# A change to a kernel

A Trainium2 kernel in raw Bass. Each change is traced through the code before it is run; then its result is given, and at the end why.

## The inputs

From the reference program:

~~~python
D_MODEL = 2048
BATCH = 1
SEQ = 256
DEPTH = 1
GRID_W = 64
CTX_LEN = 256
EPS = 1e-6
RWKV_HEADS = 16
RWKV_HEAD = 64
RWKV_DIM = RWKV_HEADS * RWKV_HEAD
DECAY_LORA = 96
AAA_LORA = 96
GATE_LORA = 256
N_DIR = 2
DECAY_SCALE = math.exp(-0.5)
LNX_EPS = 64e-5
MLA_HEADS = 16
Q_LORA = 512
KV_LORA = 512
QK_NOPE = 128
QK_ROPE = 64
V_HEAD = 128
ROPE_THETA = 10000.0
ATTN_SCALE = (QK_NOPE + QK_ROPE) ** -0.5
Q_BLOCK = 128
D_FF = 5632
CONV_W = 3
N_BRANCH = 2
RWKV_IN = 3 * RWKV_DIM + N_DIR * DECAY_LORA + N_DIR * AAA_LORA + GATE_LORA
MLA_IN = Q_LORA + KV_LORA + QK_ROPE
GATE_IN = N_BRANCH * D_MODEL
D_IN = RWKV_IN + MLA_IN + GATE_IN
RWKV_SPLITS = [RWKV_DIM, 2 * RWKV_DIM, 3 * RWKV_DIM,
               3 * RWKV_DIM + N_DIR * DECAY_LORA,
               3 * RWKV_DIM + N_DIR * (DECAY_LORA + AAA_LORA)]
DEPTH_2 = 2
D_MIX = D_MODEL
SSD_WIDTH = D_MIX // 2
SSD_HEAD_DIM = 64
SSD_HEADS = SSD_WIDTH // SSD_HEAD_DIM
SSD_GROUPS = 2
SSD_STATE = 128
SSD_CONV = 4
def setup_inputs(seed=0):
    out = dict(first_inputs(seed))
    for name, value in second_inputs(seed + 1).items():
        if name != "x":
            out[name + "_2"] = value
    return out
def setup_inputs(seed=0):
    import zlib
    import numpy as np
    out = dict(_drawn_inputs(seed))
    spreads = {}
    factors = {'norm_mix_pre': 4.386,
     'norm_mix_post': 7.419,
     'norm_ffn_pre': 6.316,
     'norm_ffn_post': 8.0,
     'rwkv_k_k': 6.653,
     'rwkv_k_a': 5.606,
     'rwkv_lnx_w': 8.0,
     'rwkv_lnx_b': 7.663,
     'mla_q_norm': 8.0,
     'mla_kv_norm': 8.0,
     'gate_b': 8.0,
     'ffn_conv_b': 8.0,
     'norm_w_2': 3.899,
     'ssd_conv_b_2': 4.838,
     'ssd_norm_w_2': 6.78,
     'cfm_conv_b_2': 8.0,
     'cfm_ln_w_2': 8.0,
     'cfm_ln_b_2': 8.0,
     'att_q_norm_w_2': 8.0,
     'att_k_norm_w_2': 8.0,
     'att_lambda_q1_2': 8.0,
     'att_lambda_k1_2': 8.0,
     'att_lambda_q2_2': 5.026,
     'att_lambda_k2_2': 3.764,
     'att_subln_w_2': 8.0,
     'ssd_d_2': 64.0}
    for name, (base, spread) in spreads.items():
        noise = np.random.default_rng([zlib.crc32(name.encode()), seed]).standard_normal(out[name].shape)
        drawn = base * np.exp(spread * noise) if base else spread * noise
        out[name] = __import__('jax').numpy.asarray(drawn.astype(out[name].dtype))
    for name, factor in factors.items():
        out[name] = (out[name] * factor).astype(out[name].dtype)
    return out
~~~

## The kernel

This version passes the check below. Parts that the changes do not touch are left out, as marked.

~~~python
import math
from contextlib import ExitStack, contextmanager
import numpy as np
import concourse.bass as bass
from concourse import mybir
F32 = mybir.dt.float32
ACT = mybir.ActivationFunctionType
ALU = mybir.AluOpType
AX = mybir.AxisListType.X
P = 128
T = 256
D = 2048
DC = D // P
EPS = 1e-6
R_DIM, R_HEADS, R_HEAD = 1024, 16, 64
RC = R_DIM // P
DLORA, GLORA = 96, 256
# ... lines 18 to 20 left out
ATTN_SCALE = (NOPE + ROPE) ** -0.5
FF = 5632
FB = FF // 512
FC = FF // P
DEPTH_2 = 2
S_HEADS, S_STATE = 16, 128
CFM_K = 31
A_HEADS = 4
SLOTS = 4
GATE_EARLY = 28
WK = 4
# ... lines 32 to 44 left out
def _pack_weights(a):
# ... lines 46 to 68 left out
    for l in range(DEPTH_2):
# ... lines 70 to 74 left out
        out += [(_chunk_tiles if n in MIX_SEVEN else _tiles)(w) for n, w in enumerate(blocks)] + [_tiles(a['w_out_2'][l])[OUT2_ORDER]]
    return np.concatenate(out, 0)
def _chunk_tiles(w):
# ... lines 78 to 84 stand in the diff
    out = []
    for n in range(0, DC, 2):
# ... lines 87 to 99 left out
def _pack_front(a):
# ... lines 101 to 105 left out
    first = _tiles(w[:, R_DIM:R_DIM + 512])
    second = _tiles(np.concatenate([w[:, o + 4 * DLORA:r_in], kpe, kpe], 1))
    return np.stack([first, second], 1).reshape(8, P, TILE)
POOL_CHUNKS = (0,)
# ... lines 110 to 118 left out
    at, out = 0, {}
# ... lines 120 to 205 left out
        self.sem, self.count, self.turn = sem, {}, {}
# ... lines 207 to 212 left out
    def up(self, eng, by=1):
        key = ('inc', id(eng))
        self.count[key] = self.count.get(key, 0) + by
        return by
    def now(self, eng):
        return self._value(('inc', id(eng)))
    def due(self, eng, by=1):
        key = ('wait', id(eng))
        self.count[key] = self.count.get(key, 0) + by
        return self._value(key)
# ... lines 223 to 225 left out
        before = {}
# ... lines 227 to 238 left out
def build_program(nc, A, out):
    ctx = ExitStack()
    with ctx:
# ... lines 242 to 247 left out
        small = ctx.enter_context(nc.sbuf_tensor("small", [P, 64], F32))
        arena = ctx.enter_context(nc.sbuf_tensor("arena", [P, ARENA], F32))
        ps = ctx.enter_context(nc.psum_tensor("ps", [P, 8, 512], F32))
        A = {**A, **{k: nc.dram_tensor(k, [P, DC * T], F32, kind="Internal").ap() for k in ("keep_h", "keep_o")},
# ... lines 252 to 254 left out
        V, S, G, M = nc.vector, nc.scalar, nc.gpsimd, nc.tensor
# ... lines 256 to 266 left out
        def C(name, *dims):
            at, n = CON[name]
            v = con[:, at:at + n]
            if len(dims) < 2:
                return v
            names = "abcde"[:len(dims)]
            return v.rearrange(f"p ({' '.join(names)}) -> p {' '.join(names)}",
                               **{x: d for x, d in zip(names, dims)})
# ... lines 275 to 281 left out
        dve_step, act_step, pool_step = line("dve_step"), line("act_step"), line("pool_step")
# ... lines 283 to 333 left out
        def column_block(pe, b, half, ktiles, moving, subs=((0, 128), (128, 128), (256, 128), (384, 128)), extra=None,
# ... lines 335 to 338 left out
            for kt in range(ktiles):
# ... lines 340 to 342 left out
                for s, sub in enumerate(subs):
# ... lines 344 to 347 left out
                    for k in range(WK):
                        kc = kt * WK + k
# ... lines 350 to 365 left out
        def rms(X, chunks, width, feats, sq, rstd, bank=0):
# ... lines 367 to 400 left out
        TMP = 24576
# ... lines 402 to 413 left out
        def load_small(a):
            first = 2 * P + 2
# ... lines 416 to 432 left out
        both = lambda kc: hh[:, :, kc, :]
        lat = lambda kc: hL[:, kc, :]
        def front_pe(p):
# ... lines 436 to 454 left out
            def piece(j, n):
# ... lines 456 to 460 left out
                for k in range(WK):
                    kc = 4 * j + k
# ... lines 463 to 477 left out
            def block(g, left):
                def some(n):
                    for _ in range(min(n, len(left))):
                        piece(*left.pop(0))
                for kt in range(4):
                    ada_tile(g, kt)
                    if kt != 2:
                        some(1)
                if g == 0:
                    norm_sum(1)
                fold(g)
                if g == 0:
                    norm_sum(0)
                some(1)
                return left
# ... lines 493 to 527 left out
        def front_dve(v):
# ... lines 529 to 563 left out
            def columns(g, at):
                v.wait_ge(col_mm.sem, g + 1)
                bias = K('b_ada', at, 4).unsqueeze(2).to_broadcast([P, 4, 2])
# ... lines 567 to 595 left out
        def shift(eng, step, X, parts, segs, mu, tmp):
            E = eng
# ... lines 598 to 617 left out
        LATE, LATE_SLOTS = 64, 4
        LATE_AT, LOADS_AT = (8, 24, 44), (4, 18, 38)
        late = view(TMP, LATE_SLOTS, WK, 512)
        part = view(TMP + 10240, LATE // 4, 512)
# ... lines 622 to 1034 left out
        HF = 4
# ... lines 1036 to 1548 left out
            def turned(n):
                for k in range(2):
                    for x in range(2):
                        a.wait_ge(ev['t_mm'], 4 * n + 2 * k + x + 1)
                        S.copy(tok[:, k, x], ps[:, 6 - 2 * k + x, :]).then_inc(ev['tok_in'], 1)
# ... lines 1554 to 1935 left out
                p.wait_ge(po['centred'].sem, 1)
# ... lines 1937 to 1989 left out
            a.wait_ge(po['centred'].sem, 1)
# ... lines 1991 to 1996 left out
            S.activation(rs16, rs16, ACT.Sqrt).then_inc(po['root'].sem, 1)
# ... lines 1998 to 2005 left out
            def first_products(half):
                full[half] += 1
                a.wait_ge(bm.full[half].sem, full[half])
                S.copy(first_of[:, half], banks_of(half)[:, :, 0, 0]).then_inc(first_in.sem, 1)
# ... lines 2010 to 2032 left out
            V.scalar_tensor_tensor(as4(yc), all4(0), -1.0 / R_HEAD, as4(y_acc), ALU.mult, ALU.add).then_inc(po['centred'].sem, 1)
# ... lines 2034 to 2039 left out
            v.wait_ge(po['root'].sem, 1)
            V.reciprocal(rs16, rs16).then_inc(po['inv_in'].sem, 1)
            v.wait_ge(po['rs_mm'].sem, 1)
            v.wait_ge(po['centred'].sem, 1)
# ... lines 2044 to 2114 left out
        def out_pe(p, ktiles, moving, before, second=None, squares=4):
            for b in range(4):
                column_block(p, bw, b % 2, ktiles, moving, before=before if b == 0 else (),
                             extra=second if b == 1 else None)
# ... lines 2119 to 2131 left out
                    .then_inc(nb["sq"].sem, nb["sq"].up(a))
# ... lines 2133 to 2135 left out
            S.activation(rsx, rsx, ACT.Sqrt).then_inc(nb["root"].sem, nb["root"].up(a))
# ... lines 2137 to 2168 left out
                S.activation(sq4[:, g], xT[:, 4 * g:4 * g + 4], ACT.Square).then_inc(nb["sq"].sem, nb["sq"].up(a))
        def wout_pe(p):
            p.wait_ge(bm.free[0].sem, bm.free[0].due(p))
            out_pe(p, 4, lambda kc: yb[:, kc, :], [lambda: p.wait_ge(yb_in.sem, yb_in.due(p))] * 4,
                   second=lambda: p.wait_ge(bm.free[1].sem, bm.free[1].due(p)))
# ... lines 2174 to 2180 left out
            ins.then_inc(nb["xs"].sem, nb["xs"].up(a))
# ... lines 2182 to 2215 left out
        def pair_pe(p, half):
# ... lines 2217 to 2219 left out
            def product(o, w, x):
                for k in range(HD):
                    mm = M.matmul(o, w[:, k], x(k), start=(k == 0), stop=(k == HD - 1))
                    if k == 0:
                        first = mm
# ... lines 2225 to 2266 left out
        def down_pe(p):
            def product(bank, b, w, x):
                n = DOWN_BATCHES[b][1] - DOWN_BATCHES[b][0]
                for k in range(n):
                    mm = M.matmul(ps[:, bank, 0:P], w[:, k], x(k), start=(b == 0 and k == 0), stop=(b == 2 and k == n - 1))
                    if k == 0:
                        first = mm
# ... lines 2274 to 2324 left out
            S.activation(rsx, rsx, ACT.Sqrt).then_inc(nb["root"].sem, nb["root"].up(a))
# ... lines 2326 to 2335 left out
        def down_sums(v, g):
# ... lines 2337 to 2340 left out
            first, second = ((ff_first[0] + 2 * g + x) % SLOTS for x in range(2))
# ... lines 2342 to 2352 left out
        def down_quarters(v, n):
            q = dq[:, n % 2].rearrange("p c (h t) -> p (c h) t", h=2)
            two = lambda x: x.unsqueeze(1).to_broadcast([P, 2, P])
            if n > 1:
# ... lines 2357 to 2360 left out
                if n == DOWN_PAIRS - 1:
                    v.sem_inc(d_acc.sem, 1)
# ... lines 2363 to 2384 left out
        def ffn_act(a):
            x_squares(a)
            wait(a, "var")
            S.activation(rs2, rs2, ACT.Sqrt).then_inc(nb["root"].sem, nb["root"].up(a))
            def gelus(i):
                a.wait_ge(conv_ready.sem, conv_ready.due(a))
                for s in range(4):
                    ins = S.activation(ge[:, s], cv[:, s], ACT.Gelu_apprx_tanh,
                                       bias=K('conv_b', 0, FC)[:, bass.ds(i * 4 + s, 1)])
                ins.then_inc(gelu_ready.sem, gelu_ready.up(a))
            def first_product(half):
                a.wait_ge(bf.full[half].sem, bf.full[half].due(a))
                S.copy(p1[:, half], ps[:, 4 * half, 0:P]).then_inc(p1_in.sem, p1_in.up(a))
# ... lines 2398 to 2412 left out
        def ffn_dve(v):
            for h in range(2):
                v.sem_inc(bf.free[h].sem, bf.free[h].up(v))
            add_to_x(v)
            for b in range(4):
                wait(v, "sq")
# ... lines 2419 to 2421 left out
            v.sem_inc(nb["ff_acc"].sem, nb["ff_acc"].up(v))
            variance(v, rs2, ps[:, 7, 0:T])
            def step(ins, ready=dve_step):
                ins.then_inc(ready.sem, ready.up(v))
                v.wait_ge(ready.sem, ready.now(v))
            def taps(i):
                tap = lambda j: K('conv_w', j * FC, FC)[:, bass.ds(i * 4, 4)].unsqueeze(2).to_broadcast([P, 4, T])
                V.tensor_tensor(cv[:], u[:], tap(1), ALU.mult).then_inc(dve_step.sem, dve_step.up(v))
                step(V.tensor_tensor(ct[:], u[:], tap(0), ALU.mult))
                step(V.tensor_tensor(cv[:, :, 1:T], cv[:, :, 1:T], ct[:, :, 0:T - 1], ALU.add))
                step(V.tensor_tensor(ct[:], u[:], tap(2), ALU.mult))
                step(V.tensor_tensor(cv[:, :, 0:T - 1], cv[:, :, 0:T - 1], ct[:, :, 1:T], ALU.add), conv_ready)
# ... lines 2434 to 2436 left out
            def whole(dst, half):
                shift = ps[:, 4 * half:4 * half + 4, T:T + 1].to_broadcast([P, 4, T])
                v.wait_ge(bf.full[half].sem, bf.full[half].due(v))
# ... lines 2440 to 2499 left out
        def K2(l, name, i=0, n=1):
            at = COL2[name][0]
            return col2[:, l, at + i:at + i + n]
        hB, yv = view(4096, DC, T), view(4096, DC, T)
        pj = view(8192, 48, T)
        qk = pj[:, 20:28]
        xc = view(20480, 12, T)
        cu, cc = view(23552, 4, T), view(24576, 4, T)
        vT = view(25600, 2, 512)
        xdt = view(26624, 2, S_HEADS, 64)
        zdt, adt, dtv, av, acs = (view(28672 + 32 * n, 2, S_HEADS) for n in range(5))
        ea, lamv = view(28832, S_HEADS), view(28848, 8)
        cbm = view(28928, 2, 384)
        dd, dm = view(29696, 2, 384), view(30464, 2, 384)
        sqa = view(31232, 8, T)
        ys, sqs = view(33280, 8, T), view(35328, 8, T)
        cx, csq = view(33280, 4, T), view(34304, 4, T)
        ctap, mean_c, rs_c = view(35328, T), view(35584, T), view(35840, T)
# ... lines 2518 to 2522 left out
        N = {n: again(f"b2_{n}") for n in (
            "dt_mm z_in lnd dt_in a_in v_mm xs_mm cb_mm "
            "conv silu glu_s glu taps taps_pool ea "
            "bc_mm diff dec dmul y_mm y_out v_in xs_in").split()}
        hX = view(16384, DC, T)
        def norm2_pe(p):
            wait(p, "acc")
            for c in range(4):
                mm = M.matmul(ps[:, 4, 0:T], C('ones'), sq4[:, 0, c], start=(c == 0), stop=(c == 3))
            mm.then_inc(nb["sum"].sem, nb["sum"].up(p))
# ... lines 2533 to 2539 stand in the diff
                    ins = S.activation(hX[:, c], xT[:, c], ACT.Copy, scale=K2(l, 'norm', c))
                ins.then_inc(nb["hx"].sem, nb["hx"].up(a))
                S.activation(sq4[:, g], xT[:, 4 * g:4 * g + 4], ACT.Square).then_inc(nb["sq"].sem, nb["sq"].up(a))
            wait(a, "var")
            S.activation(rsx, rsx, ACT.Sqrt).then_inc(nb["root"].sem, nb["root"].up(a))
# ... lines 2545 to 2548 left out
        def norm2_dve(v, l):
            if l == 0:
                wait(v, "sq", 3)
                square_sums(v, 1, 2)
            wait(v, "sq")
            square_sums(v, 3)
            v.sem_inc(nb["acc"].sem, nb["acc"].up(v))
# ... lines 2556 to 2560 left out
        at = {n: again(f"att_{n}") for n in (
            "sq ms_in root normed lam_in s_mm s_max s_exp w_in t_mm t_in o_mm o_in osq om_mm om_in oroot").split()}
        mb = Banks("mix", again)
        def drained_by(l, n):
            return 1 + (2 * l + (n - 1) // 2 if n % 2 else 3 * l + n // 2 + 1)
        MPAIRS = 2 * len(MIX_SEVEN)
        m_full, m_quarters, m_sums, m_p1, m_rows, m_small = (again(f"mix7_{n}") for n in (
            "full quarters sums p1 rows small").split())
        M_T = [view(at, HD, P) for at in (26624, 27648, 28928, 29952)]
        M_S = [[view(at + 1024 * i, HD, P) for i in range(4)] for at in (36096,)] +\
            [[view(at, HD, P) for at in (40192, 41216, 42240, 25600)]]
# ... lines 2572 to 2578 stand in the diff
                slot = take_tile(p)
                at_tile.append((slot, filled[slot].count['wait', id(p)]))
                return quadrants(slot)
            def product(o, w, x):
                for n in range(HD):
                    mm = M.matmul(o, w[:, n], x(n), start=(n == 0), stop=(n == HD - 1))
                    if n == 0:
                        first = mm
                return first, mm
# ... lines 2588 to 2591 left out
            product(X[:, 0:P], A11, lambda n: hB[:, n, 0:P])[0].then_inc(slot_left.sem, slot_left.up(p))
# ... lines 2593 to 2597 left out
            p.wait_ge(m_sums.sem, MPAIRS * l + k + 1)
# ... lines 2599 to 2601 left out
            product(X[:, 3 * P:4 * P], S4, lambda n: hB[:, HD + n, P:T])[1].then_inc(m_full.sem, 1)
# ... lines 2603 to 2613 left out
        def mix_sums(v, l, k):
            for slot, value in pair_tiles[l, k]:
                v.wait_ge(filled[slot].sem, value)
            (A11, A12), (A21, A22) = (quadrants(slot) for slot, _ in pair_tiles[l, k])
            S1, S2, S3, S4 = M_S[pair_half(k)]
            V.tensor_tensor(S1, A21, A22, ALU.add).then_inc(dve_step.sem, dve_step.up(v))
            V.tensor_tensor(S3, A11, A21, ALU.subtract).then_inc(dve_step.sem, dve_step.up(v))
            v.wait_ge(dve_step.sem, dve_step.now(v))
            V.tensor_tensor(S2, S1, A11, ALU.subtract).then_inc(dve_step.sem, dve_step.up(v))
            v.wait_ge(dve_step.sem, dve_step.now(v))
            V.tensor_tensor(S4, A12, S2, ALU.subtract).then_inc(m_sums.sem, 1)
        def mix_quarters(v, l, k):
            h = pair_half(k)
            c = 4 * MIX_SEVEN[k // 2] + 2 * (k % 2)
            q = pj[:, c:c + 2].rearrange("p c (h t) -> p (c h) t", h=2)
            two = lambda x: x.unsqueeze(1).to_broadcast([P, 2, P])
            bank = lambda n: ps[:, 4 * h + n, 0:4 * P].rearrange("p (n t) -> p n t", n=4)
            v.wait_ge(m_p1.sem, MPAIRS * l + k + 1)
            V.tensor_tensor(q[:, 0:4:3], two(m_first[:, h]), bank(0)[:, 1:3], ALU.add).then_inc(dve_step.sem, dve_step.up(v))
            v.wait_ge(dve_step.sem, dve_step.now(v))
            V.tensor_tensor(q[:, 1:3], two(q[:, 3]), bank(1)[:, 0:2], ALU.add).then_inc(dve_step.sem, dve_step.up(v))
            v.wait_ge(dve_step.sem, dve_step.now(v))
            V.tensor_tensor(q[:, 3], q[:, 2], bank(1)[:, 0], ALU.add).then_inc(dve_step.sem, dve_step.up(v))
            v.wait_ge(dve_step.sem, dve_step.now(v))
            V.tensor_tensor(q[:, 1:3], q[:, 1:3], ps[:, 4 * h:4 * h + 2, 3 * P:4 * P], ALU.add).then_inc(m_quarters.sem, 1)
            v.wait_ge(m_quarters.sem, MPAIRS * l + k + 1)
        XORD = [8, 9, 10, 11] + list(range(8))
        def scan_sums(p, h):
            if h >= 4:
                p.wait_ge(N['diff'].sem, N['diff'].due(p))
            M.matmul(ps[:, (h + 2) % 4, 0:T], av[:, 0, h:h + 1].to_broadcast([P, P]), C('upto', 2, T)[:, 0], start=True, stop=False)
            M.matmul(ps[:, (h + 2) % 4, P:T], av[:, 1, h:h + 1].to_broadcast([P, P]), C('upto', 2, T)[:, 1, P:T],
                     start=False, stop=True).then_inc(N['bc_mm'].sem, N['bc_mm'].up(p))
        def scan_diff(v, h):
            v.wait_ge(N['bc_mm'].sem, N['bc_mm'].due(v))
            V.tensor_scalar(dd[:, h % 2, 0:T], ps[:, (h + 2) % 4, 0:T], acs[:, 0, h:h + 1], 0.0, ALU.subtract, ALU.min)\
                .then_inc(dve_step.sem, dve_step.up(v))
            V.tensor_scalar(dd[:, h % 2, T:T + P], ps[:, (h + 2) % 4, P:T], acs[:, 1, h:h + 1], 0.0, ALU.subtract, ALU.min)\
                .then_inc(N['diff'].sem, N['diff'].up(v))
# ... lines 2653 to 2676 stand in the diff
            def chunkwise(bank, matrix, src, ready):
# ... lines 2678 to 2695 stand in the diff
                hx()
            column_block(p, mb, 0, 4, lambda kc: hX[:, kc, :],
                         before=([hx, hx, hx_sum, hx], [lambda: wait(p, "hx", 3), hx_sum, lambda: None, lambda: None])[l])
            wait(p, "hb", 4)
            for tau in range(2):
                for k in range(DC):
# ... lines 2702 to 2719 stand in the diff
            seven(11, lambda: chunkwise(6, 'rot_att', qk[:, 4:8], at['normed']))
            p.wait_ge(m_small.sem, 6 * l + 5)
            for tau in range(2):
                for c in range(4):
                    mm = M.transpose(ps[:, 2 + tau, c * P:(c + 1) * P], pj[:, 28 + c, tau * P:(tau + 1) * P], C('ident'))
            mm.then_inc(N['v_mm'].sem, N['v_mm'].up(p))
            p.wait_ge(N['silu'].sem, N['silu'].due(p, 12))
            def xs(tau, bank):
                for c in range(8):
                    mm = M.transpose(ps[:, bank + c // 4, (c % 4) * P:(c % 4 + 1) * P],
                                     xc[:, c, tau * P:(tau + 1) * P], C('ident'))
                mm.then_inc(N['xs_mm'].sem, N['xs_mm'].up(p))
            p.wait_ge(m_quarters.sem, MPAIRS * l + 13)
            xs(0, 0)
            p.wait_ge(m_quarters.sem, MPAIRS * l + 14)
            p.wait_ge(m_small.sem, 6 * l + 6)
            for g in range(2):
                M.matmul(ps[:, 4 + g, 0:T], xc[:, 8 + g, 0:P], xc[:, 10 + g], start=True, stop=True)
                mm = M.matmul(ps[:, 4 + g, T:T + P], xc[:, 8 + g, P:T], xc[:, 10 + g, P:T], start=True, stop=True)
            mm.then_inc(N['cb_mm'].sem, N['cb_mm'].up(p))
            p.wait_ge(N['v_in'].sem, N['v_in'].due(p))
            scan_sums(p, 0)
# ... lines 2742 to 2756 stand in the diff
                    S.copy(m_first[:, pair_half(k)], ps[:, 4 * pair_half(k), 0:P]).then_inc(m_p1.sem, 1)
            def small_in(dst, bank):
                src = ps[:, bank, 0:T] if len(dst.shape) == 2 else\
                    ps[:, bank:bank + 2, :].rearrange("p b (c t) -> p b c t", c=2)
                to = dst if len(dst.shape) == 2 else dst.rearrange("p (b c) t -> p b c t", c=2)
                S.copy(to, src).then_inc(m_small.sem, 1)
            def projected(n):
                a.wait_ge(m_quarters.sem, MPAIRS * l + 2 * MIX_SEVEN.index(n) + 2)
            def root(line_in, x, line_out):
                a.wait_ge(line_in.sem, line_in.due(a))
                S.activation(x, x, ACT.Sqrt).then_inc(line_out.sem, line_out.up(a))
# ... lines 2768 to 2774 stand in the diff
            S.activation(ea, K2(l, 'a_log', 0, 16), ACT.Exp).then_inc(N['ea'].sem, N['ea'].up(a))
            S.activation(adt[:], adt[:], ACT.Ln, bias=1.0).then_inc(N['lnd'].sem, N['lnd'].up(a))
# ... lines 2777 to 2807 stand in the diff
            for c in range(4):
# ... lines 2809 to 2822 stand in the diff
            silu(44, 4)
        def cfm_taps(eng, step, E, l, chunks):
            for c in chunks:
                E.tensor_scalar(cc[:, c], cu[:, c], K2(l, 'c_conv_w', 4 * (CFM_K - 1) + c),
                                               K2(l, 'c_conv_b', c), ALU.mult, ALU.add)\
                    .then_inc(step.sem, step.up(eng))
                eng.wait_ge(step.sem, step.now(eng))
            for j in range(1, CFM_K):
                for c in chunks:
                    if E is G:
                        E.tensor_scalar(ctap[:, j:T], cu[:, c, 0:T - j],
                                                       K2(l, 'c_conv_w', 4 * (CFM_K - 1 - j) + c), None, ALU.mult)\
                            .then_inc(step.sem, step.up(eng))
                        eng.wait_ge(step.sem, step.now(eng))
                        E.tensor_tensor(cc[:, c, j:T], cc[:, c, j:T], ctap[:, j:T], ALU.add)\
                            .then_inc(step.sem, step.up(eng))
                        eng.wait_ge(step.sem, step.now(eng))
                        continue
                    E.scalar_tensor_tensor(cc[:, c, j:T], cu[:, c, 0:T - j],
                                                          K2(l, 'c_conv_w', 4 * (CFM_K - 1 - j) + c), cc[:, c, j:T],
                                                          ALU.mult, ALU.add)\
                        .then_inc(step.sem, step.up(eng))
                    eng.wait_ge(step.sem, step.now(eng))
        def mix_pool(g, l):
            g.wait_ge(N['glu_s'].sem, N['glu_s'].due(g))
            G.tensor_tensor(cu[:], pj[:, 0:4], pj[:, 4:8], ALU.mult).then_inc(N['glu'].sem, N['glu'].up(g))
            g.wait_ge(N['glu'].sem, N['glu'].now(g))
            cfm_taps(g, pool_step, G, l, POOL_CHUNKS)
            g.sem_inc(N['taps_pool'].sem, N['taps_pool'].up(g))
        def mix_dve(v, l):
            lam4 = K2(l, 'lam', 0, 4).rearrange("p (a b) -> p a b", b=2)
            V.tensor_tensor(lamv[:, 0:2].unsqueeze(2), lam4[:, :, 0:1], lam4[:, :, 1:2], ALU.mult)\
                .then_inc(at['lam_in'].sem, at['lam_in'].up(v))
# ... lines 2856 to 2862 stand in the diff
            v.wait_ge(N['dt_mm'].sem, N['dt_mm'].due(v))
            bias = over(K2(l, 'dt_b', 0, 16), 2, S_HEADS)
            V.tensor_tensor(zdt[:], ps[:, 7, 0:32].rearrange("p (a b) -> p a b", a=2), bias, ALU.add)\
# ... lines 2866 to 2871 left out
            v.sem_inc(N['z_in'].sem, N['z_in'].up(v))
            mix_sums(v, l, 1)
# ... lines 2874 to 2876 left out
                .then_inc(dve_step.sem, dve_step.up(v))
            v.wait_ge(dve_step.sem, dve_step.now(v))
# ... lines 2879 to 2913 stand in the diff
                V.reciprocal(m, m).then_inc(dve_step.sem, dve_step.up(v))
                v.wait_ge(dve_step.sem, dve_step.now(v))
                V.scalar_tensor_tensor(x, x, K2(l, ('kn_w', 'qn_w')[half]), m, ALU.mult, ALU.mult)\
                    .then_inc(at['normed'].sem, at['normed'].up(v))
                v.wait_ge(at['normed'].sem, at['normed'].now(v))
            def layer_normed():
                small(9)
# ... lines 2921 to 2923 left out
                v.wait_ge(lx['root'].sem, lx['root'].due(v))
# ... lines 2925 to 2928 left out
            def turned(half):
                x, m = qk[:, 4 * half:4 * half + 4], sqa[:, 4 * half:4 * half + 4]
                small(10 + half)
                V.tensor_tensor(m, m, over(C('sin_att'), 4, T), ALU.mult).then_inc(dve_step.sem, dve_step.up(v))
                V.tensor_tensor(x, x, over(C('cos_att'), 4, T), ALU.mult).then_inc(dve_step.sem, dve_step.up(v))
# ... lines 2934 to 2944 stand in the diff
                if k in work:
                    work[k]()
            def steps_times_x(tau, bank):
                v.wait_ge(N['xs_mm'].sem, N['xs_mm'].due(v))
                V.tensor_tensor(
                    xdt[:, tau].rearrange("p (b h) k -> p b h k", b=2),
                    ps[:, bank:bank + 2, :].rearrange("p b (h k) -> p b h k", h=8),
                    dtv[:, tau].rearrange("p (b h) -> p b h", b=2).unsqueeze(3).to_broadcast([P, 2, 8, 64]), ALU.mult)\
                    .then_inc(dve_step.sem, dve_step.up(v))
                v.wait_ge(dve_step.sem, dve_step.now(v))
            steps_times_x(0, 0)
            v.sem_inc(N['xs_in'].sem, N['xs_in'].up(v))
            v.wait_ge(N['cb_mm'].sem, N['cb_mm'].due(v))
            for g in range(2):
                V.tensor_tensor(cbm[:, g, 0:T], ps[:, 4 + g, 0:T], C('upto', 2, T)[:, 0], ALU.mult)\
                    .then_inc(dve_step.sem, dve_step.up(v))
                V.tensor_tensor(cbm[:, g, T:T + P], ps[:, 4 + g, T:T + P], C('upto', 2, T)[:, 1, P:T], ALU.mult)\
                    .then_inc(dve_step.sem, dve_step.up(v))
                v.wait_ge(dve_step.sem, dve_step.now(v))
            scan_diff(v, 0)
            scan_diff(v, 1)
            steps_times_x(1, 6)
        def ssd_pe(p):
            p.wait_ge(N['xs_in'].sem, N['xs_in'].due(p))
# ... lines 2969 to 2985 left out
        def piece_copies(a, l, *js):
            for j in js:
                a.wait_ge(piece_done.sem, 2 * OUT2_PIECES * l + j + 1)
                dst = piece_sum[j // 2][:, 2 * (j % 2):2 * (j % 2) + 2].rearrange("p c t -> p (c t)")
                S.copy(dst, ps[:, PIECE_BANK[j], :]).then_inc(piece_in2.sem, 1)
        rms_s = rms(ys, 8, T, 1024, sqs, rs_s, bank=7)
        def ssd_act(a, l):
            for h in range(S_HEADS):
                a.wait_ge(N['diff'].sem, N['diff'].due(a))
                S.activation(dd[:, h % 2], dd[:, h % 2], ACT.Exp).then_inc(N['dec'].sem, N['dec'].up(a))
# ... lines 2996 to 2998 left out
        def ssd_dve(v, l):
# ... lines 3000 to 3012 left out
            V.tensor_tensor(yv[:, 8:12], cx[:], pj[:, 40:44], ALU.mult).then_inc(dve_step.sem, dve_step.up(v))
            v.wait_ge(dve_step.sem, dve_step.now(v))
            v.wait_ge(N['y_mm'].sem, N['y_mm'].due(v, 2))
            for c in range(8):
# ... lines 3017 to 3021 left out
                if c % 2 == 1:
                    v.sem_inc(y_read.sem, y_read.up(v))
            V.tensor_tensor(ys[:], ys[:], pj[:, 32:40], ALU.mult).then_inc(dve_step.sem, dve_step.up(v))
            v.wait_ge(dve_step.sem, dve_step.now(v))
            v.sem_inc(N['y_out'].sem, N['y_out'].up(v))
# ... lines 3027 to 3029 left out
        def att_pe(p, l):
# ... lines 3031 to 3065 left out
            def out_tiles(b, kts, first, last):
                for kt in kts:
# ... lines 3068 to 3074 left out
                    if kt == last:
                        mm.then_inc(bo.full[b % 2].sem, bo.full[b % 2].up(p))
# ... lines 3077 to 3122 left out
        def att_act(a, l):
            def exps(h):
                a.wait_ge(at['s_max'].sem, at['s_max'].due(a))
                b = h % 2
                for c in range(2):
                    for qt, (lo, hi) in enumerate(((0, P), (P, P + T))):
                        n = 2 * c + qt
                        ins = S.activation(sa[:, b, c, lo:hi], sa[:, b, c, lo:hi], ACT.Exp,
                                           bias=small[:, 16 * b + 4 + n:16 * b + 5 + n], scale=1.0 / 8,
                                           accum_out=small[:, 16 * b + 8 + n:16 * b + 9 + n])
                ins.then_inc(at['s_exp'].sem, at['s_exp'].up(a))
            def turn(h):
                a.wait_ge(at['t_mm'].sem, at['t_mm'].due(a))
                S.copy(wT[:, h % 2], ps[:, 4 + h % 2, 0:384]).then_inc(at['t_in'].sem, at['t_in'].up(a))
# ... lines 3137 to 3150 left out
            S.activation(sqa[:, 0:4], oa[:], ACT.Square).then_inc(at['osq'].sem, at['osq'].up(a))
            a.wait_ge(at['om_in'].sem, at['om_in'].due(a))
            S.activation(sqa[:, 0:4], sqa[:, 0:4], ACT.Sqrt).then_inc(at['oroot'].sem, at['oroot'].up(a))
        def att_dve(v, l):
# ... lines 3155 to 3179 left out
            def mix(h):
# ... lines 3181 to 3188 left out
                for qt, (lo, hi) in enumerate(((0, P), (P, P + T))):
# ... lines 3190 to 3195 left out
                    ready = at['w_in'] if qt else dve_step
# ... lines 3197 to 3260 left out
        block = ctx.enter_context(nc.Block())
# ... lines 3262 to 3327 left out
    up = lambda w, w0: np.concatenate([w.transpose(1, 0, 2).reshape(DLORA, 2 * R_DIM), w0.reshape(1, 2 * R_DIM), np.zeros((15, 2 * R_DIM), np.float32)], 0)
# ... lines 3329 to 3354 left out
~~~

## The check

Each version is built for the chip and then run in the instruction-level simulator with its race detector on. The run must end, and the outputs must be finite and agree with the reference within bounds. A version can fail by a data race, a semaphore race, a deadlock, NaN or inf, wrong values, a read of memory that it has not written, or a refusal by the build. The simulator fills memory that was never written with NaN and refuses most reads of bytes that still belong to an earlier tile.

## Change 1, to the kernel above

~~~diff
--- before.py
+++ after.py
@@ -78,7 +78,7 @@
     return w.reshape(DC, P, -1, P).transpose(2, 1, 0, 3).reshape(-1, P, TILE)
 OUT2_PIECES = 3
 OUT2_ORDER = [4 * b + 2 for b in range(OUT2_PIECES)] + [0, 1, 4, 5, 3, 7, 8, 9, 11, 12, 13, 14, 15]
-MIX_SEVEN = (1, 6, 7, 8, 9, 10, 11)
+MIX_SEVEN = tuple(range(1, 12))
 DOWN_BATCHES = ((0, 8), (8, 16), (16, FC // 2))
 def _down_tiles(w):
     w = w.reshape(FC // 4, 2, 2, P, DC, P).transpose(4, 3, 1, 0, 2, 5).reshape(DC, P, 2, FC // 2, P)
@@ -2533,7 +2533,6 @@
         def norm2_act(a, l):
             if l == 0:
                 a.sem_inc(mb.free[0].sem, mb.free[0].up(a))
-                a.sem_inc(mb.free[1].sem, mb.free[1].up(a))
             for g in range(4):
                 wait(a, "x_new")
                 for c in range(4 * g, 4 * g + 4):
@@ -2572,7 +2571,7 @@
         m_first = view(30976, 2, P)
         pair_tiles = {}
         def pair_half(k):
-            return (k + 1) % 2 if k < 2 else k % 2
+            return (k + 1) % 2
         def mix_pair(p, l, k):
             h, at_tile = pair_half(k), []
             def tile():
@@ -2653,24 +2652,22 @@
             v.wait_ge(dve_step.sem, dve_step.now(v))
             v.wait_ge(N['diff'].sem, N['diff'].now(v))
         def mix_pe(p, l):
-            block = lambda n, extra=None: column_block(p, mb, n % 2, 4, lambda kc: hB[:, kc, :], extra=extra)
-            second = lambda bank: ps[:, bank, T:2 * T]
             def cumulative():
                 p.wait_ge(N['z_in'].sem, N['z_in'].due(p))
                 p.wait_ge(N['a_in'].sem, N['a_in'].due(p))
-                o = second(4)
+                o = ps[:, 6]
                 M.matmul(o[:, 0:16], C('upto', 2, T)[:, 0, 0:P], av[:, 0], start=True, stop=True)
                 M.matmul(o[:, 16:32], C('upto', 2, T)[:, 0, P:T], av[:, 0], start=True, stop=False)
                 M.matmul(o[:, 16:32], C('upto', 2, T)[:, 1, P:T], av[:, 1], start=False, stop=True)
                 p.wait_ge(at['lam_in'].sem, at['lam_in'].due(p))
-                M.matmul(second(5)[:, 0:2], C('ones'), lamv[:, 0:2], start=True, stop=True)
+                M.matmul(ps[:, 7, 64:66], C('ones'), lamv[:, 0:2], start=True, stop=True)
             def sums(bank, src):
                 for c in range(4):
                     M.matmul(ps[:, bank, 0:T], C('ones'), src[:, c], start=(c == 0), stop=(c == 3))
             def mean():
                 p.wait_ge(N['taps'].sem, N['taps'].due(p))
                 p.wait_ge(N['taps_pool'].sem, N['taps_pool'].due(p))
-                sums(2, cc)
+                sums(6, cc)
             def variance():
                 p.wait_ge(lx['sq'].sem, lx['sq'].due(p))
                 sums(6, csq)
@@ -2678,18 +2675,17 @@
                 p.wait_ge(ready.sem, ready.due(p))
                 for c in range(4):
                     M.matmul(ps[:, bank + c // 2, c % 2 * T:(c % 2 + 1) * T], C(matrix), src[:, c], start=True, stop=True)
-            def seven(n, extra):
-                base, k = MPAIRS * l, 2 * MIX_SEVEN.index(n)
-                if n == 6:
-                    p.wait_ge(mb.free[0].sem, drained_by(l, 4))
-                    p.wait_ge(mb.free[1].sem, drained_by(l, 5))
+            def seven(n, first=None, second=None):
+                k = 2 * MIX_SEVEN.index(n)
                 if n > 7:
                     p.wait_ge(m_small.sem, 6 * l + n - 7)
-                extra()
+                if first:
+                    first()
                 for i in (k, k + 1):
-                    if n > 6:
-                        p.wait_ge(m_quarters.sem, base + i - 1)
+                    p.wait_ge(m_quarters.sem, MPAIRS * l + i - 1)
                     mix_pair(p, l, i)
+                    if i == k and second:
+                        second()
             hx = lambda: wait(p, "hx")
             def hx_sum():
                 norm2_pe(p)
@@ -2702,18 +2698,16 @@
                     mm = M.matmul(ps[:, 7, tau * S_HEADS:(tau + 1) * S_HEADS], hB[:, k, tau * P:(tau + 1) * P],
                                   dtw[:, l, k, :], start=(k == 0), stop=(k == DC - 1))
             mm.then_inc(N['dt_mm'].sem, N['dt_mm'].up(p))
-            p.wait_ge(mb.free[1].sem, drained_by(l, 1))
             mix_pair(p, l, 0)
-            p.wait_ge(mb.free[0].sem, drained_by(l, 0))
+            p.wait_ge(mb.free[0].sem, l + 2)
             mix_pair(p, l, 1)
-            p.wait_ge(m_quarters.sem, MPAIRS * l + 2)
-            block(2)
+            seven(2)
             p.wait_ge(N['dt_in'].sem, N['dt_in'].due(p))
-            block(3, cumulative)
-            block(4)
-            block(5)
-            seven(6, mean)
-            seven(7, lambda: chunkwise(6, 'halves', sqa[:, 0:4], at['sq']))
+            seven(3, cumulative)
+            seven(4)
+            seven(5)
+            seven(6, None, lambda: chunkwise(2, 'halves', sqa[:, 0:4], at['sq']))
+            seven(7, None, mean)
             seven(8, lambda: chunkwise(2, 'halves', sqa[:, 4:8], at['sq']))
             seven(9, variance)
             seven(10, lambda: chunkwise(2, 'rot_att', qk[:, 0:4], at['normed']))
@@ -2742,15 +2736,6 @@
             scan_sums(p, 1)
             xs(1, 6)
         def mix_act(a, l):
-            def drain_block(half, dst, extra=()):
-                a.wait_ge(mb.full[half].sem, mb.full[half].due(a))
-                for func, to, src in extra:
-                    S.activation(to, src, func).then_inc(act_step.sem, act_step.up(a))
-                S.copy(dst, ps[:, 4 * half:4 * half + 4, 0:T]).then_inc(act_step.sem, act_step.up(a))
-                a.wait_ge(act_step.sem, act_step.now(a))
-                a.sem_inc(mb.free[half].sem, mb.free[half].up(a))
-            def chunk4(n):
-                return pj[:, 4 * n:4 * n + 4]
             def first_products(*ks):
                 for k in ks:
                     a.wait_ge(m_full.sem, MPAIRS * l + k + 1)
@@ -2768,7 +2753,6 @@
             def silu(n, chunks):
                 S.activation(pj[:, n:n + chunks], pj[:, n:n + chunks], ACT.Silu).then_inc(act_step.sem, act_step.up(a))
                 a.wait_ge(act_step.sem, act_step.now(a))
-            mb.full[0].due(a)
             a.wait_ge(N['z_in'].sem, N['z_in'].due(a))
             S.activation(adt[:], adt[:], ACT.Exp, scale=-1.0).then_inc(act_step.sem, act_step.up(a))
             a.wait_ge(act_step.sem, act_step.now(a))
@@ -2777,31 +2761,38 @@
             first_products(0, 1)
             a.wait_ge(m_quarters.sem, MPAIRS * l + 2)
             S.activation(pj[:, 4:8], pj[:, 4:8], ACT.Sigmoid).then_inc(N['glu_s'].sem, N['glu_s'].up(a))
-            for n in range(2, 6):
-                drain_block(n % 2, chunk4(n), [(ACT.Copy, acs[:], ps[:, 4, T:T + 32].rearrange("p (a b) -> p a b", a=2)),
-                                               (ACT.Exp, lamv[:, 2:4], ps[:, 5, T:T + 2])] if n == 3 else ())
+            def conv_silus(g):
+                for c in XORD[3 * g:3 * g + 3]:
+                    a.wait_ge(N['conv'].sem, N['conv'].due(a))
+                    S.activation(xc[:, c], xc[:, c], ACT.Silu, bias=K2(l, 's_conv_b', c))\
+                        .then_inc(N['silu'].sem, N['silu'].up(a))
+            first_products(2, 3, 4)
+            S.copy(acs[:], ps[:, 6, 0:32].rearrange("p (a b) -> p a b", a=2)).then_inc(act_step.sem, act_step.up(a))
+            S.activation(lamv[:, 2:4], ps[:, 7, 64:66], ACT.Exp).then_inc(act_step.sem, act_step.up(a))
+            a.wait_ge(act_step.sem, act_step.now(a))
+            first_products(5, 6, 7, 8, 9)
+            projected(5)
             S.activation(sqa[:, 0:4], qk[:, 0:4], ACT.Square).then_inc(at['sq'].sem, at['sq'].up(a))
-            for c in XORD:
-                a.wait_ge(N['conv'].sem, N['conv'].due(a))
-                S.activation(xc[:, c], xc[:, c], ACT.Silu, bias=K2(l, 's_conv_b', c))\
-                    .then_inc(N['silu'].sem, N['silu'].up(a))
-            first_products(2)
-            small_in(mean_c, 2)
-            first_products(3)
+            first_products(10)
+            small_in(sqa[:, 0:4], 2)
+            root(at['ms_in'], sqa[:, 0:4], at['root'])
+            first_products(11)
             projected(6)
             S.activation(sqa[:, 4:8], qk[:, 4:8], ACT.Square).then_inc(at['sq'].sem, at['sq'].up(a))
+            first_products(12)
+            small_in(mean_c, 6)
             a.wait_ge(lx['centred'].sem, lx['centred'].due(a))
             S.activation(csq[:], cx[:], ACT.Square).then_inc(lx['sq'].sem, lx['sq'].up(a))
-            first_products(4)
-            small_in(sqa[:, 0:4], 6)
-            root(at['ms_in'], sqa[:, 0:4], at['root'])
-            first_products(5, 6)
+            first_products(13, 14)
             small_in(sqa[:, 4:8], 2)
             root(at['ms_in'], sqa[:, 4:8], at['root'])
-            first_products(7, 8)
+            first_products(15)
+            conv_silus(0)
+            first_products(16)
             small_in(rs_c, 6)
             root(lx['var_in'], rs_c, lx['root'])
-            first_products(9)
+            first_products(17)
+            conv_silus(1)
             projected(9)
             silu(32, 8)
             a.wait_ge(lx['norm'].sem, lx['norm'].due(a))
@@ -2809,14 +2800,16 @@
                 S.activation(cx[:, c], cx[:, c], ACT.Silu, scale=K2(l, 'ln_w', c), bias=K2(l, 'ln_b', c))\
                     .then_inc(act_step.sem, act_step.up(a))
                 a.wait_ge(act_step.sem, act_step.now(a))
-            first_products(10)
+            first_products(18)
             small_in(sqa[:, 0:4], 2)
-            first_products(11)
+            first_products(19)
+            conv_silus(2)
             projected(10)
             silu(40, 4)
-            first_products(12)
+            first_products(20)
             small_in(sqa[:, 4:8], 6)
-            first_products(13)
+            conv_silus(3)
+            first_products(21)
             a.wait_ge(N['v_mm'].sem, N['v_mm'].due(a))
             S.copy(vT[:], ps[:, 2:4, :]).then_inc(N['v_in'].sem, N['v_in'].up(a))
             projected(11)
@@ -2856,7 +2849,7 @@
             v.wait_ge(at['lam_in'].sem, at['lam_in'].now(v))
             mix_rows(v, l)
             mix_sums(v, l, 0)
-            v.wait_ge(mb.full[0].sem, 3 * l + 1)
+            v.wait_ge(mb.full[0].sem, l + 1)
             V.tensor_tensor(pj[:, 0:4], ps[:, 0:4, 0:T], over(rsx, 4, T), ALU.mult).then_inc(dve_step.sem, dve_step.up(v))
             v.wait_ge(dve_step.sem, dve_step.now(v))
             v.sem_inc(mb.free[0].sem, mb.free[0].up(v))
@@ -2879,35 +2872,47 @@
             V.scalar_tensor_tensor(av[:], dtv[:], -1.0, over(ea, 2, S_HEADS), ALU.mult, ALU.mult)\
                 .then_inc(N['a_in'].sem, N['a_in'].up(v))
             v.wait_ge(N['a_in'].sem, N['a_in'].now(v))
-            mix_quarters(v, l, 0)
-            mix_quarters(v, l, 1)
-            v.wait_ge(N['glu'].sem, N['glu'].due(v))
-            cfm_taps(v, dve_step, V, l, [c for c in range(4) if c not in POOL_CHUNKS])
-            v.sem_inc(N['taps'].sem, N['taps'].up(v))
-            for n, c in enumerate(XORD):
-                if n % 4 == 0:
-                    block = 2 + n // 4
-                    v.wait_ge(mb.free[block % 2].sem, drained_by(l, block))
-                src, dst = pj[:, 8 + n], xc[:, c]
-                V.tensor_scalar(dst, src, K2(l, 's_conv_w', 36 + c), None, ALU.mult)\
-                    .then_inc(dve_step.sem, dve_step.up(v))
-                v.wait_ge(dve_step.sem, dve_step.now(v))
-                for j in range(1, 4):
-                    ins = V.scalar_tensor_tensor(dst[:, j:T], src[:, 0:T - j], K2(l, 's_conv_w', 12 * (3 - j) + c),
-                                                 dst[:, j:T], ALU.mult, ALU.add)
-                    ready = N['conv'] if j == 3 else dve_step
-                    ins.then_inc(ready.sem, ready.up(v))
-                    v.wait_ge(ready.sem, ready.now(v))
+            def conv(g):
+                chunks = XORD[3 * g:3 * g + 3]
+                for j in range(4):
+                    for c in chunks:
+                        src, dst = pj[:, 8 + XORD.index(c)], xc[:, c]
+                        if j == 0:
+                            ins = V.tensor_scalar(dst, src, K2(l, 's_conv_w', 36 + c), None, ALU.mult)
+                        else:
+                            ins = V.scalar_tensor_tensor(dst[:, j:T], src[:, 0:T - j], K2(l, 's_conv_w', 12 * (3 - j) + c),
+                                                         dst[:, j:T], ALU.mult, ALU.add)
+                        if j == 3:
+                            ins.then_inc(N['conv'].sem, N['conv'].up(v))
+                        else:
+                            ins.then_inc(dve_step.sem, dve_step.up(v))
+                            v.wait_ge(dve_step.sem, dve_step.now(v) - (2 if c != chunks[2] or j < 2 else 0))
+                v.wait_ge(N['conv'].sem, N['conv'].now(v))
+            def taps(part):
+                if part == 0:
+                    v.wait_ge(N['glu'].sem, N['glu'].due(v))
+                chunks = [c for c in range(4) if c not in POOL_CHUNKS]
+                todo = [(j, c) for j in range(CFM_K) for c in chunks][10 * part:10 * part + 10]
+                for j, c in todo:
+                    w = K2(l, 'c_conv_w', 4 * (CFM_K - 1 - j) + c)
+                    if j == 0:
+                        ins = V.tensor_scalar(cc[:, c], cu[:, c], w, K2(l, 'c_conv_b', c), ALU.mult, ALU.add)
+                    else:
+                        ins = V.scalar_tensor_tensor(cc[:, c, j:T], cu[:, c, 0:T - j], w, cc[:, c, j:T], ALU.mult, ALU.add)
+                    ins.then_inc(dve_step.sem, dve_step.up(v))
+                    v.wait_ge(dve_step.sem, dve_step.now(v) - (2 if (j, c) != todo[-1] else 0))
+                if (CFM_K - 1, chunks[-1]) in todo:
+                    v.sem_inc(N['taps'].sem, N['taps'].up(v))
             def small(n):
                 v.wait_ge(m_small.sem, 6 * l + n - 5)
             def centred():
-                small(6)
+                small(7)
                 V.scalar_tensor_tensor(cx[:], over(mean_c, 4, T), -1.0 / 512, cc[:], ALU.mult, ALU.add)\
                     .then_inc(lx['centred'].sem, lx['centred'].up(v))
                 v.wait_ge(lx['centred'].sem, lx['centred'].now(v))
             def normed(half):
                 x, m = qk[:, 4 * half:4 * half + 4], sqa[:, 4 * half:4 * half + 4]
-                small(7 + half)
+                small(6 + 2 * half)
                 V.tensor_scalar(m, m, 1.0 / 64, EPS, ALU.mult, ALU.add).then_inc(at['ms_in'].sem, at['ms_in'].up(v))
                 v.wait_ge(at['ms_in'].sem, at['ms_in'].now(v))
                 v.wait_ge(at['root'].sem, at['root'].due(v))
@@ -2934,11 +2939,10 @@
                 v.wait_ge(dve_step.sem, dve_step.now(v))
                 V.tensor_tensor(x, x, m, ALU.add).then_inc(dve_step.sem, dve_step.up(v))
                 v.wait_ge(dve_step.sem, dve_step.now(v))
-            mix_sums(v, l, 2)
-            mix_sums(v, l, 3)
-            work = {2: centred, 4: lambda: normed(0), 6: lambda: normed(1), 8: layer_normed,
-                    10: lambda: turned(0), 12: lambda: turned(1)}
-            for k in range(2, MPAIRS):
+            work = {**{1 + n: (lambda n=n: taps(n)) for n in range(9)}, 10: lambda: normed(0), 11: lambda: taps(9),
+                    12: centred, 14: lambda: normed(1), 16: layer_normed, 18: lambda: turned(0), 20: lambda: turned(1),
+                    **{13 + 2 * g: (lambda g=g: conv(g)) for g in range(4)}}
+            for k in range(MPAIRS):
                 mix_quarters(v, l, k)
                 if k + 2 < MPAIRS:
                     mix_sums(v, l, k + 2)
~~~

### Trace

**1. Hunks in order.**
- `MIX_SEVEN` grows from seven blocks to 1..11, so `MPAIRS` goes from 14 to 22. The packing of blocks 2..5 and every `MPAIRS * l + ...` count move with it.
- `norm2_act` loses its increment of `mb.free[1]`.
- `pair_half(k)` becomes `(k + 1) % 2`. Even pairs take banks 4 and 5, odd pairs take banks 0 and 1. The `M_S` halves follow.
- `mix_pe`: `block` goes. The cumulative sums move to bank 6 columns 0:32, lambda to bank 7 columns 64:66, the mean to bank 6. `seven` gains `first` and `second`.
- `mix_pe` body: blocks 2..5 become `seven`. Block 6 carries a chunkwise product into banks 2 and 3 as `second`; block 7 carries `mean` as `second`.
- `mix_act`: `drain_block` goes. The order of `first_products`, `small_in` and the new `conv_silus` changes.
- `mix_dve`: the wait on `mb.full[0]` becomes `l + 1`. `conv` and `taps` are sliced into `work`. `small` indices change, and one loop runs over 22 pairs.

**2. Packing and tiles.** `_chunk_tiles if n in MIX_SEVEN` now covers the same blocks that `seven` consumes. Each pair reads `(A11, A12), (A21, A22)` from two tiles, so a block still takes four. `c = 4 * MIX_SEVEN[k // 2] + 2 * (k % 2)` gives 4 for k=0, 24 for k=10 and 46 for k=21, the last writing chunks 46..47 of `pj`'s 48. This closes.

**3. `mb.free` and `mb.full`.** `mb.free[0]` gets one from ACT at l=0 and one from DVE per layer, so after the drain of layer l it stands at l+2, matching `p.wait_ge(mb.free[0].sem, l + 2)`. `mb.full[0]` now rises once per layer, matching `l + 1`. The removed ACT drains were the other contributors to `mb.free[0]`, and their waits on `mb.full` left with them. Closed.

**4. Cumulative in bank 6.** Does ACT read it too early? `seven(3, cumulative)` runs it as `first`, before pair 4. ACT does `first_products(2, 3, 4)` before `S.copy(acs[:], ps[:, 6, 0:32]...)`, and pair 4's `m_full` follows the sums on PE. The Trainium skill's TensorE page states that matmuls complete in program order, so the copy is covered. Lambda in bank 7 closes on the same wait. The earlier DVE read of `ps[:, 7, 0:32]` is ordered by the `z_in` wait.

**5. `taps`.** 31 taps times 3 chunks give 93 entries: parts 0..8 take ten each, part 9 takes three, including (30, 3). Each instruction needs the one three places earlier. After issuing i the wait is `now - 2`, so i-2 is complete before i+1 starts. At the end of a part the wait is full. Closed.

**6. `conv(g)`.** Three chunks by four taps have the same distance of three. At j=2 on `chunks[2]` the wait is full, so the three j=3 writes are safe. Sources `pj[:, 8..19]` are finished by quarters 7; the first `conv` runs after quarters 13. Closed.

**7. The block 6 side product.** The sequence is:

`for i in (k, k + 1): ... mix_pair(p, l, i)` and then `if i == k and second: second()`.

For n=6, k=10. PE issues pair 10, whose last printed product does `.then_inc(m_full.sem, 1)`, then `chunkwise(2, 'halves', sqa[:, 0:4], at['sq'])`, then pair 11. The chunkwise matmuls write banks 2 and 3 and increment nothing.

ACT runs `Square ... then_inc(at['sq'])`, `first_products(10)`, `small_in(sqa[:, 0:4], 2)`. Does anything before that last copy order it after the chunkwise? `first_products(10)` waits `m_full >= MPAIRS * l + 11`, which is 11 at l=0. That is pair 10's own increment, issued before the chunkwise. PE's order protects only what precedes the increment. `small_in` has no wait of its own:

`S.copy(to, src).then_inc(m_small.sem, 1)`.

So ACT reads `ps[:, 2:4, :]` while PE may be writing it. The first increment after the chunkwise is pair 11's, and ACT waits for that only at `first_products(11)`, after the copy.

In the old code `extra()` ran before the pair and the read followed that pair's `m_full`; moving the product to `second` broke that cover. The PSUM page adds that a TensorE write and a ScalarE read in the same bank and quadrant collide. This suspicion does not close.

There is also a write after read here. ACT copies into `sqa[:, 0:4]`, which the chunkwise uses as its moving operand. No wait orders that either.

**8. Mean, the same shape.** `seven(7, None, mean)` runs `mean` after pair 12. ACT does `first_products(12)` and then `small_in(mean_c, 6)`, which waits for `m_full` 13 only. `mean` additionally waits for `taps` and `taps_pool`; DVE publishes `taps` only in `taps(9)`, after quarters 11. The bank 6 read may therefore precede the write altogether. A second unordered pair.

**9. The other side products.** Blocks 8, 9, 10 and 11 pass `first`. Their reads follow `first_products(14)`, `(16)`, `(18)` and `(20)`, whose pairs come after the product. Each closes on `m_full`. Bank 2 reuse is held by `m_small` 1, 3 and 5; bank 6 reuse by 2, 4 and 6.

**10. The tail.** Unchanged lines remain: `p.wait_ge(m_quarters.sem, MPAIRS * l + 13)` before `xs(0, 0)`, and `+ 14` before the `cb` products. With 14 pairs these named the last two. With 22 the last are 20 (banks 4, 5) and 21 (banks 0, 1).

PE's latest quarters wait is `base + 20`, before pair 21. Its `silu` wait is met by `conv_silus(3)`, which sits before `first_products(21)` on ACT. So `xs(0, 0)` may overwrite banks 0 and 1 before ACT copies bank 0 and before DVE's `mix_quarters(21)`, which comes after `turned(1)`. The `cb` writes to banks 4 and 5 are likewise unordered against `mix_quarters(20)`; `m_small` 6 proves only that ACT is past `first_products(20)`.

**11. Scratch overlap.** `M_S[1][3]` at 25600 shares bytes with `vT`. Its last user is pair 20, and `vT` is copied after `first_products(21)`. Closed.

**12. Could a hang come first?** Up to pair 10, PE waits for quarters i-2, DVE quarters wait for ACT's `m_p1`, and ACT waits for `m_full`. DVE's `taps(0)` waits for `glu`, which needs `glu_s` after quarters 1, already issued by DVE. `projected(5)` needs quarters 9, which need `first_products(9)`, issued earlier on ACT. No cycle appears before pair 10.

**13. Weighing.** The earliest fault is step 7 in layer 0: ACT's read of banks 2 and 3 has no order against the PE writes, whatever the timing. Steps 8 and 10 repeat the kind later. Wrong values would follow without a detector, but with it on the unordered accesses should be reported first. The forecast is a data race.

Verdict before the run: it fails with a data race (chance of passing: 3 in 100).

### Result

The version failed with a data race.

~~~text
PsumBankConflict: PSUM bank conflict (core 0): Activation READ(ps) and the earlier PE WRITE(ps) both use PSUM bank 2, partitions 0-31, and nothing orders them: the earlier instruction is PE instruction #9619 and engine Activation is only synchronized with PE instructions through #9617.
Prior Instruction I-9319 :  PE Matmult out=[dt.float32@ps_set+1280:[[4096, 128], [1, 256]]] in=[dt.float32@arena_set+31488:[[43480, 128], [1, 256]], dt.float32@con_set+258:[[3460, 128], [1, 128]]] start_tensor_calc=True stop_tensor_calc=True tile_size=(128, 128) tile_position=(0, 0) 
Current Instruction I-13666 : ACT TensorCopy out=[dt.float32@arena_set+31232:[[43480, 128], [1, 1024]]] in=[dt.float32@ps_set+1024:[[4096, 128], [1, 1024]]]  update:S[mla_o_mm]++1
~~~

## Trying a fix

Step 7 found it: ACT's read at ps+1024 is `small_in(sqa[:, 0:4], 2)`; PE's #9619, writing ps+1280, is the chunkwise product after pair 10's increment, #9617. Reads must follow the next pair's `m_full`. Steps 8 and 10 name the mean and the stale 13 and 14, mended too.

~~~diff
--- before.py
+++ after.py
@@ -2724,7 +2724,6 @@
                                      xc[:, c, tau * P:(tau + 1) * P], C('ident'))
                 mm.then_inc(N['xs_mm'].sem, N['xs_mm'].up(p))
-            p.wait_ge(m_quarters.sem, MPAIRS * l + 13)
+            p.wait_ge(m_quarters.sem, MPAIRS * (l + 1))
             xs(0, 0)
-            p.wait_ge(m_quarters.sem, MPAIRS * l + 14)
             p.wait_ge(m_small.sem, 6 * l + 6)
             for g in range(2):
@@ -2774,15 +2773,14 @@
             projected(5)
             S.activation(sqa[:, 0:4], qk[:, 0:4], ACT.Square).then_inc(at['sq'].sem, at['sq'].up(a))
-            first_products(10)
+            first_products(10, 11)
             small_in(sqa[:, 0:4], 2)
             root(at['ms_in'], sqa[:, 0:4], at['root'])
-            first_products(11)
             projected(6)
             S.activation(sqa[:, 4:8], qk[:, 4:8], ACT.Square).then_inc(at['sq'].sem, at['sq'].up(a))
-            first_products(12)
+            first_products(12, 13)
             small_in(mean_c, 6)
             a.wait_ge(lx['centred'].sem, lx['centred'].due(a))
             S.activation(csq[:], cx[:], ACT.Square).then_inc(lx['sq'].sem, lx['sq'].up(a))
-            first_products(13, 14)
+            first_products(14)
             small_in(sqa[:, 4:8], 2)
             root(at['ms_in'], sqa[:, 4:8], at['root'])
~~~

Pairs 11 and 13 raise `m_full` after the side products, so both copies become ordered. Pair 11 needs quarters 9 and sums 11, pair 13 quarters 11 and sums 13; DVE has issued all before `normed(0)` and `centred` wait, so no cycle appears. The tail waits for all 22 quarters, whose ACT products precede the `v_mm` wait. Left-out bank or arena users, above all in layer 1, remain the risk. Chance of passing: 82 in 100.

The patched version passed the check.

The pass confirms that waiting for the next pair's `m_full` orders both copies, and that the tail's wait for all 22 quarters builds and runs; no hunk was tested alone, and the patched version was not run on a chip. It cures the fault. Each copy needs only the side product before it, and now also waits for the printed products of pair 11 or 13 up to the `m_full` increment; an increment on the side product's own last matmul, awaited by ACT, would order the copy as well, so the try's "must" is stricter than the rule. That #9617 is pair 10's increment is likely, since lines of `mix_pair` are left out.

## Why change 1 failed

The deciding rule is the PSUM page's: a TensorE write and a ScalarE read of one bank and quadrant need an order. Before the change `extra()` ran ahead of its pair, so that pair's `m_full` covered the read. The Trainium skill's TensorE page says that matmuls complete in program order, which is why the following pair's increment covers the product now.

On a chip. Colliding reads mostly return wrong data, by the PSUM page. A read before the write gives stale sums.

The trace in hindsight. The forecast was right, and step 7 decided it with the pair that the message names.

One false detail in step 7: "The first increment after the chunkwise is pair 11's, and ACT waits for that". A printed `slot_left` increment comes earlier in pair 11; ACT waits for the `m_full` on its last printed product. The finding stands.

Step 8's mean fault and step 10's tail fault are real by the code, but the failing run stopped before either. The patched version removes both, the first through `first_products(12, 13)`, the second through the wait for `MPAIRS * (l + 1)`.

The run reached pair 10's copy, as step 12 expected. Step 3 rested partly on left-out `column_block` lines. Step 2 is inexact in saying that `_chunk_tiles` covers the same blocks that `seven` consumes: `MIX_SEVEN` also holds block 1, which `mix_pair(p, l, 0)` and `mix_pair(p, l, 1)` take directly; its conclusion stands.

To carry over. When PE work without an increment of its own moves from before a signalling matmul group to after it, check that every reader of its result, and every writer over its operands, is ordered after its last matmul, for example by a wait, its own or one reached through another engine's increment, for an increment on that matmul or on a later one. When the pair count grows, recount literal waits such as `+ 13`.
